# Two gated attention layers, then two mixer, cross-attention and MLP layers

A Trainium2 kernel in Tile, and a series of changes to it. Each change is traced through the code, then its result is given.

The kernel keeps the activations feature-major in eight resident `x` tiles of 128 by 512 and runs everything as an unrolled Python trace. Each fp32 operand of `mm3` is split into an F32R `hi` and a remainder `lo`, and `mm3` adds three TensorE products into PSUM. `unit` streams weights through two `raw`, two `whi` and two `wlo` slots, ScalarE makes the `hi` copies and the exponentials, VectorE the remainders and elementwise work, and GpSimd the power in `rstd_tm`. The closing steps of a `Norm` are deferred as hooks that `tick` runs between matmul groups. Tile derives the waits between accesses to a tile from the reads and writes of the tiles and hands out the slots of each tag in the order of first writes.

## The inputs

The reference program's inputs, by name, type and shape:

~~~text
x: float32 [1, 512, 1024]
norm_g: float32 [2, 1024]
w_in: float32 [2, 1024, 6660]
b_forget: float32 [2, 4]
sinks: float32 [2, 6]
w_br_a: float32 [2, 256, 1024]
w_br_b: float32 [2, 384, 1024]
w_br_c: float32 [2, 384, 1024]
w_out: float32 [2, 1024, 1024]
final_norm_g: float32 [1024]
mem_2: float32 [1, 256, 1024]
rel_bias_2: float32 [32, 4]
mem_norm_g_2: float32 [1024]
norm_mix_g_2: float32 [2, 1024]
norm_xattn_g_2: float32 [2, 1024]
norm_mlp_g_2: float32 [2, 1024]
final_norm_g_2: float32 [1024]
ab_w_in_2: float32 [1, 1024, 2048]
ab_w_out_2: float32 [1, 1024, 1024]
lambda_q1_2: float32 [1, 64]
lambda_k1_2: float32 [1, 64]
lambda_q2_2: float32 [1, 64]
lambda_k2_2: float32 [1, 64]
subln_g_2: float32 [1, 128]
pool_w_2: float32 [1, 4, 128, 128]
pool_scale_2: float32 [1, 512]
conv_w_in_2: float32 [1, 1024, 3072]
conv_w_2: float32 [1, 3, 1024]
conv_w_out_2: float32 [1, 1024, 1024]
xattn_wq_2: float32 [2, 1024, 1024]
xattn_wkv_2: float32 [2, 1024, 2048]
xattn_wo_2: float32 [2, 1024, 1024]
mlp_w1_2: float32 [2, 1024, 4096]
mlp_w2_2: float32 [2, 4096, 1024]
~~~

## The kernel

This version passes the check below.

~~~python
import math
from contextlib import ExitStack
import numpy as np
import concourse.bass as bass
import concourse.tile as tile
from concourse import mybir
from concourse._compat import with_exitstack
F32 = mybir.dt.float32
F32R = mybir.dt.float32r
BF16 = mybir.dt.bfloat16
F16 = mybir.dt.float16
AF = mybir.ActivationFunctionType
ALU = mybir.AluOpType
AX = mybir.AxisListType
PSUM = bass.MemoryType.PSUM
DRAM = bass.MemoryType.DRAM
P = 128
S = 512
D = 1024
KC = D // P
NT = S // P
EPS = 1e-6
NEG = -(2.0 ** 100)
BUFS = dict(raw=2, whi=2, wlo=2, xhi=8, xlo=8, y=16, mg=16, qk=8, P0=2, P1=2, P2=2, P3=2, pth=2, ptl=2,
            gt=4, yt=1, nt=3, sz=2, RB=2, small=16, wide=5)
class Norm:
    def __init__(self, kr, x, g, n=S):
        self.kr, self.x, self.g, self.n = kr, x, g, n
        self.acc = None
        self.hi, self.lo = [None] * KC, [None] * KC
    def chunk(self, k):
        kr, nc, n = self.kr, self.kr.nc, self.n
        xk = self.x[k]
        if self.g is not None:
            gk = self.g[:, k:k + 1]
            hi = kr.tl("xhi", F32R)
            lo = kr.tl("xlo", F32R)
            nc.scalar.activation(hi[:, :n], xk, AF.Identity, scale=gk)
            nc.vector.scalar_tensor_tensor(lo[:, :n], xk, gk, hi[:, :n].bitcast(F32), op0=ALU.mult, op1=ALU.subtract)
            self.hi[k], self.lo[k] = hi, lo
        if self.acc is None:
            self.acc = kr.tl("nt")
            nc.scalar.activation(self.acc[:, :n], xk, AF.Square)
        else:
            sq = kr.tl("nt")
            nc.scalar.activation(sq[:, :n], xk, AF.Square)
            nc.vector.tensor_tensor(self.acc[:, :n], self.acc[:, :n], sq[:, :n], op=ALU.add)
    def finish(self, row=True, square=False):
        self.steps = [self.per_token] + [self.per_row] * (row or square)
        self.keep_row, self.square = row, square
        self.kr.hooks = list(self.steps)
        return self
    def per_token(self):
        self._rs = self.kr.rstd_tm(self.acc, self.n, 1.0 / D)
    def per_row(self):
        kr, n = self.kr, self.n
        ps = kr.row_form(self._rs, n)
        self._RB = kr.tl("RB")
        kr.nc.scalar.copy(self._RB[:, :n], ps[:, :n])
        if self.square:
            self._RB2 = kr.tl("RB")
            kr.nc.vector.tensor_tensor(self._RB2[:, :n], self._RB[:, :n], self._RB[:, :n], op=ALU.mult)
    @property
    def rs(self):
        while not hasattr(self, "_rs"):
            self.kr.tick()
        return self._rs
    @property
    def RB(self):
        while not hasattr(self, "_RB"):
            self.kr.tick()
        return self._RB
    @property
    def RB2(self):
        while not hasattr(self, "_RB2"):
            self.kr.tick()
        return self._RB2
class JointNorm(Norm):
    def __init__(self, kr, x, gf, g):
        both = kr.cpool.tile([P, KC], F32, name="g_joint")
        kr.nc.vector.tensor_tensor(both, gf, g, op=ALU.mult)
        super().__init__(kr, x, both)
        self.gf, self.acc2 = gf, None
    def chunk(self, k):
        kr, nc = self.kr, self.kr.nc
        super().chunk(k)
        gk = self.gf[:, k:k + 1]
        if self.acc2 is None:
            self.acc2 = kr.tl("nt")
            nc.scalar.activation(self.acc2, self.x[k], AF.Square, scale=gk)
        else:
            sq = kr.tl("nt")
            nc.scalar.activation(sq, self.x[k], AF.Square, scale=gk)
            nc.vector.tensor_tensor(self.acc2, self.acc2, sq, op=ALU.add)
    def per_token(self):
        kr, nc = self.kr, self.kr.nc
        self.rs1 = kr.rstd_tm(self.acc, S, 1.0 / D)
        r2, rs = kr.sm(NT), kr.sm(NT)
        nc.vector.tensor_tensor(r2, self.rs1, self.rs1, op=ALU.mult)
        nc.vector.tensor_tensor(rs, self.rs1, kr.rstd_tm(self.acc2, S, 1.0 / D, r2), op=ALU.mult)
        self._rs = rs
    def per_row(self):
        kr, nc = self.kr, self.kr.nc
        super().per_row()
        ps = kr.row_form(self.rs1, S)
        RB = kr.tl("RB")
        nc.scalar.copy(RB, ps)
        for k in range(KC):
            nc.vector.scalar_tensor_tensor(self.x[k], self.x[k], self.gf[:, k:k + 1], RB, op0=ALU.mult, op1=ALU.mult)
class Kernel:
    def __init__(self, ctx, tc, t, out):
        self.ctx, self.tc, self.nc, self.t, self.out = ctx, tc, tc.nc, t, out
        self.pool = ctx.enter_context(tc.tile_pool(name="work", bufs=1))
        self.cpool = ctx.enter_context(tc.tile_pool(name="const", bufs=1))
        self.ps = ctx.enter_context(tc.tile_pool(name="ps", bufs=1, space=PSUM))
        self.dram = ctx.enter_context(tc.tile_pool(name="dram", bufs=1, space=DRAM))
        self.n = 0
        self.hooks = []
        self.ahead = []
    def tick(self):
        if self.hooks:
            self.hooks.pop(0)()
    def tl(self, tag, dt=F32, shape=(P, S)):
        self.n += 1
        return self.pool.tile(list(shape), dt, tag=tag, name=f"{tag}_{self.n}", bufs=BUFS[tag])
    def sm(self, w):
        self.n += 1
        tag, full = ("small", 4) if w <= 4 else ("wide", 16)
        return self.pool.tile([P, full], F32, tag=tag, name=f"sm_{self.n}", bufs=BUFS[tag])[:, :w]
    def psum(self, tag):
        self.n += 1
        return self.ps.tile([P, S], F32, tag=tag, name=f"ps_{tag}_{self.n}", bufs=dict(acc=4, s=2, t=1, o=1)[tag])
    def const(self, name, dt=F32, pool=None):
        ap = self.t[name]
        c = (pool or self.cpool).tile(list(ap.shape), F32, name=f"c_{name}")
        self.nc.sync.dma_start(c, ap)
        if dt == F32:
            return c
        return self.recast(name, c, dt, pool)
    def recast(self, name, src, dt, pool=None):
        c = (pool or self.cpool).tile([src.shape[0], src.shape[1]], dt, name=f"cc_{name}")
        self.nc.vector.tensor_copy(c, src)
        return c
    def const_via_tmp(self, name, dt, pool=None):
        ap = self.t[name]
        n = ap.shape[1]
        tmp = self.tl("gt")
        self.nc.sync.dma_start(tmp[:ap.shape[0], :n], ap)
        return self.recast(name, tmp[:ap.shape[0], :n], dt, pool)
    def consts(self):
        nc = self.nc
        self.ident = self.const("ident")
        self.identR = self.recast("identR", self.ident, F32R)
        self.identB = self.recast("identB", self.ident, BF16)
        self.flipR = self.const_via_tmp("flip", F32R)
        self.ones = self.cpool.tile([P, P], F32, name="ones")
        nc.vector.memset(self.ones, 1.0)
        self.mhalf = self.cpool.tile([P, 4], F32, name="mhalf")
        nc.gpsimd.memset(self.mhalf, -0.5)
    def g(self, name):
        o, w = VEC[name]
        return self.vec[:, o:o + w]
    def load(self, ap):
        raw = self.tl("raw", F32, (P, D))
        self.nc.sync.dma_start(raw[:, :ap.shape[-1]], ap)
        return raw
    def unit(self, ap):
        nc, f = self.nc, ap.shape[-1]
        raw = self.ahead.pop(0) if self.ahead else self.load(ap)
        hi = self.tl("whi", F32R, (P, D))
        lo = self.tl("wlo", F32R, (P, D))
        nc.scalar.copy(hi[:, :f], raw[:, :f])
        nc.vector.tensor_tensor(lo[:, :f], raw[:, :f], hi[:, :f].bitcast(F32), op=ALU.subtract)
        return hi, lo
    def mm3(self, ps, lh, ll, rh, rl, start, stop):
        mm = self.nc.tensor.matmul
        mm(ps, lh, rh, start=start, stop=False)
        mm(ps, lh, rl, start=False, stop=False)
        mm(ps, ll, rh, start=False, stop=stop)
    def fm_into(self, ps, hi, lo, xh, xl, ks, n=S, start=True, stop=True, w0=0):
        for i, k in enumerate(ks):
            c = slice((k - w0) * P, (k - w0 + 1) * P)
            self.mm3(ps[:, :n], hi[:, c], lo[:, c], xh[k][:, :n], xl[k][:, :n],
                     start and i == 0, stop and i == len(ks) - 1)
    def fm(self, ap, xh, xl, ks=tuple(range(KC)), n=S):
        hi, lo = self.unit(ap)
        ps = self.psum("acc")
        self.fm_into(ps, hi, lo, xh, xl, ks, n)
        self.tick()
        return ps
    def tm(self, aps, xh, xl, ncol, nt=NT, between=None):
        acc = [self.psum("acc") for _ in range(nt)]
        k = 0
        for u in range(aps.shape[0]):
            hi, lo = self.unit(aps[u])
            for j in range(2):
                c = slice(j * ncol, (j + 1) * ncol)
                for i in range(nt):
                    q = slice(i * P, (i + 1) * P)
                    self.mm3(acc[i][:, :ncol], xh[k][:, q], xl[k][:, q], hi[:, c], lo[:, c], k == 0, k == KC - 1)
                k += 1
            if between is not None:
                between(u)
            elif u > 1:
                self.tick()
        return acc
    def split(self, src, tag_hi, tag_lo, scale=None, n=S):
        nc = self.nc
        hi = self.tl(tag_hi, F32R)
        lo = self.tl(tag_lo, F32R)
        self.split_into(hi[:, :n], lo[:, :n], src, scale)
        return hi, lo
    def split_into(self, hi, lo, src, scale=None):
        nc = self.nc
        if scale is None:
            nc.scalar.copy(hi, src)
            nc.vector.tensor_tensor(lo, src, hi.bitcast(F32), op=ALU.subtract)
        else:
            nc.scalar.activation(hi, src, AF.Identity, scale=scale)
            nc.vector.scalar_tensor_tensor(lo, src, scale, hi.bitcast(F32), op0=ALU.mult, op1=ALU.subtract)
    def rstd_tm(self, acc, n, scale, times=None):
        nc, nt = self.nc, n // P
        ps = self.psum("t")
        for i in range(nt):
            nc.tensor.matmul(ps[:, i:i + 1], acc[:, i * P:(i + 1) * P], self.ones[:, 0:1], start=i == 0, stop=i == nt - 1)
        v = self.sm(nt)
        if times is None:
            nc.vector.tensor_scalar(v, ps[:, :nt], scale, EPS, op0=ALU.mult, op1=ALU.add)
        else:
            nc.vector.scalar_tensor_tensor(v, ps[:, :nt], scale, times, op0=ALU.mult, op1=ALU.mult)
            nc.vector.tensor_scalar(v, v, EPS, None, op0=ALU.add)
        rs = self.sm(nt)
        nc.gpsimd.tensor_tensor(rs, v, self.mhalf[:, :nt], op=ALU.pow)
        return rs
    def row_form(self, rs, n):
        nc = self.nc
        d = self.tl("nt")
        for i in range(n // P):
            nc.vector.tensor_scalar(d[:, i * P:(i + 1) * P], self.ident, rs[:, i:i + 1], None, op0=ALU.mult)
        ps = self.psum("t")
        nc.tensor.matmul(ps[:, :n], self.ones, d[:, :n], start=True, stop=True)
        return ps
    def residual(self, k, ps, nm, scale=None):
        nc = self.nc
        if scale is None:
            nc.vector.tensor_tensor(self.x[k], self.x[k], ps, op=ALU.add)
        else:
            t = self.tl("gt")
            nc.vector.tensor_tensor(t, ps, scale, op=ALU.mult)
            nc.vector.tensor_tensor(self.x[k], self.x[k], t, op=ALU.add)
        if nm is not None:
            nm.chunk(k)
    def causal_tile(self, i, rows, qh, ql, kh, kl, extra, tag=None):
        nc, mm = self.nc, self.nc.tensor.matmul
        n = P * (i + 1)
        q = slice(i * P, (i + 1) * P)
        ps = self.psum("s")
        mm(ps[:, :n], qh[rows, q], kh[rows, :n], start=True, stop=False)
        mm(ps[:, :n], qh[rows, q], kl[rows, :n], start=False, stop=False)
        mm(ps[:, :n], ql[rows, q], kh[rows, :n], start=False, stop=False)
        ex = extra(i, n)
        for e, (lhsT, rhs, c) in enumerate(ex):
            mm(ps[:, c:n], lhsT, rhs, start=False, stop=e == len(ex) - 1)
        nm, den, r = self.sm(1), self.sm(1), self.sm(1)
        nc.vector.tensor_reduce(nm, ps[:, :n], axis=AX.X, op=ALU.max, negate=True)
        p = self.tl(tag) if tag else self.tl(f"P{i}", F32, (P, n))
        nc.scalar.activation(p[:, :n], ps[:, :n], AF.Exp, bias=nm, accum_out=den)
        nc.vector.reciprocal(r, den)
        return p, r
    def causal_probs(self, *args):
        pr = []
        for i in range(NT):
            p, r = self.causal_tile(i, *args)
            self.normalise(p, P * (i + 1), r)
            pr.append(p)
        return pr
    def normalise(self, p, n, r):
        self.nc.vector.tensor_scalar(p[:, :n], p[:, :n], r, None, op0=ALU.mult)
    def causal_pv(self, pr, vh, vl):
        nc = self.nc
        where = {}
        for grp in ((0,), (1, 3), (2,)):
            t = self.psum("t")
            o = 0
            for j in grp:
                where[j] = (len(where), o)
                for i in range(j, NT):
                    nc.tensor.transpose(t[:, o:o + P], pr[i][:, j * P:(j + 1) * P], self.ident)
                    o += P
            hi, lo = self.split(t[:, :o], "pth", "ptl", n=o)
            o = 0
            for j in grp:
                w = (NT - j) * P
                where[j] = (hi[:, o:o + w], lo[:, o:o + w])
                o += w
        ps = self.psum("o")
        for j in range(NT):
            hi, lo = where[j]
            self.mm3(ps[:, j * P:], vh(j), vl(j), hi, lo, j == 0, j == NT - 1)
        return ps
    def band_scores(self, rows, qh, ql, kh, kl, sink):
        nc, mm = self.nc, self.nc.tensor.matmul
        den, nm = self.sm(NT), self.sm(NT)
        pr, pss = [], []
        for i2 in range(2):
            ps = self.psum("s")
            pss.append(ps)
            for i in (2 * i2, 2 * i2 + 1):
                q = slice(i * P, (i + 1) * P)
                k0 = max(i - 1, 0) * P
                o = 2 * P * (i % 2) + (P if i == 0 else 0)
                e = 2 * P * (i % 2) + 2 * P
                mm(ps[:, o:e], qh[rows, q], kh[rows, k0:(i + 1) * P], start=True, stop=False)
                mm(ps[:, o:e], qh[rows, q], kl[rows, k0:(i + 1) * P], start=False, stop=False)
                mm(ps[:, o:e], ql[rows, q], kh[rows, k0:(i + 1) * P], start=False, stop=False)
                mm(ps[:, o:e], self.identB, self.bandB[:, (P if i == 0 else 0):], start=False, stop=True)
                nc.vector.tensor_reduce(nm[:, i:i + 1], ps[:, o:e], axis=AX.X, op=ALU.max, negate=True)
        nsk, sk = sink
        m = self.sm(NT)
        nc.vector.tensor_scalar(m, nm, nsk, None, op0=ALU.min)
        for i in range(NT):
            o = 2 * P * (i % 2) + (P if i == 0 else 0)
            e = 2 * P * (i % 2) + 2 * P
            if i % 2 == 0:
                p = self.tl("P3")
                pr.append(p)
            nc.scalar.activation(p[:, o:e], pss[i // 2][:, o:e], AF.Exp, bias=m[:, i:i + 1], accum_out=den[:, i:i + 1])
        es = self.sm(NT)
        nc.scalar.activation(es, m, AF.Exp, bias=sk)
        d2 = self.sm(NT)
        nc.vector.tensor_tensor(d2, den, es, op=ALU.add)
        r = self.sm(NT)
        nc.vector.reciprocal(r, d2)
        for i in range(NT):
            o = 2 * P * (i % 2) + (P if i == 0 else 0)
            e = 2 * P * (i % 2) + 2 * P
            p = pr[i // 2]
            nc.vector.tensor_scalar(p[:, o:e], p[:, o:e], r[:, i:i + 1], None, op0=ALU.mult)
        return pr
    def band_pv(self, pr, vh, vl):
        nc = self.nc
        def blk(i, j):
            o = 2 * P * (i % 2) + (P if j == i else 0)
            return pr[i // 2][:, o:o + P]
        got = {}
        for grp in ((0, 1), (2, 3)):
            t = self.psum("t")
            o = 0
            spans = []
            for j in grp:
                b = o
                for i in range(j, min(j + 2, NT)):
                    nc.tensor.transpose(t[:, o:o + P], blk(i, j), self.ident)
                    o += P
                spans.append((j, b, o))
            hi, lo = self.split(t[:, :o], "pth", "ptl", n=o)
            for j, b, e in spans:
                got[j] = (hi[:, b:e], lo[:, b:e])
        ps = self.psum("o")
        for c, j in enumerate((0, 2, 1, 3)):
            hi, lo = got[j]
            w = hi.shape[1]
            self.mm3(ps[:, j * P:j * P + w], vh(j), vl(j), hi, lo, c == 0, c == 3)
        return ps
    def z_gate(self, ap, nm):
        nc = self.nc
        ps = self.fm(ap, nm.hi, nm.lo)
        z = self.tl("gt")
        nc.vector.tensor_tensor(z, ps, nm.RB, op=ALU.mult)
        th = self.tl("gt")
        nc.scalar.activation(th, z, AF.Tanh, scale=0.5)
        sz = self.tl("sz")
        nc.vector.scalar_tensor_tensor(sz, th, 1.0, z, op0=ALU.add, op1=ALU.mult)
        return sz
    def qk_plain(self, ap, nm, scale):
        nc = self.nc
        ps = self.fm(ap, nm.hi, nm.lo)
        q = self.tl("gt")
        nc.vector.scalar_tensor_tensor(q, ps, scale, nm.RB, op0=ALU.mult, op1=ALU.mult)
        return self.split(q, "qk", "qk")
    def qk_rope(self, ap, nm, scale, cc, ss):
        nc = self.nc
        ps = self.fm(ap, nm.hi, nm.lo)
        raw = self.tl("gt")
        nc.scalar.copy(raw, ps)
        sw = self.tl("gt")
        for b in range(4):
            o = b ^ 1
            nc.sync.dma_start(sw[32 * b:32 * b + 32, :], raw[32 * o:32 * o + 32, :])
        nc.vector.scalar_tensor_tensor(raw, raw, scale, cc, op0=ALU.mult, op1=ALU.mult)
        nc.vector.scalar_tensor_tensor(sw, sw, scale, ss, op0=ALU.mult, op1=ALU.mult)
        nc.vector.tensor_tensor(raw, raw, sw, op=ALU.add)
        return self.split(raw, "qk", "qk")
    def gated(self, yt, ps, sz, r):
        rows = slice(64 * r, 64 * r + 64)
        self.nc.vector.tensor_tensor(yt[rows, :], ps[rows, :], sz[rows, :], op=ALU.mult)
    def first_layer(self, l, nm, nxt, cp):
        nc, t = self.nc, self.t
        wf, wa, wv = t["w_fm"][l], t["w_va"][l], t["w_vbc"][l]
        yh, yl = [None] * KC, [None] * KC
        def close(c, yt):
            yh[c], yl[c] = self.split(yt, "y", "y", scale=0.5)
        acc = self.tm(wa, nm.hi, nm.lo, 260)
        zf = self.sm(16)
        vah = [self.tl("mg", F32R) for _ in range(2)]
        val = [self.tl("mg", F32R) for _ in range(2)]
        for i in range(NT):
            rs = nm.rs[:, i:i + 1]
            nc.vector.scalar_tensor_tensor(zf[:, 4 * i:4 * i + 4], acc[i][:, 256:260], rs, self.bf[:, 4 * l:4 * l + 4],
                                           op0=ALU.mult, op1=ALU.add)
            c = slice(256 * (i % 2), 256 * (i % 2) + 256)
            self.split_into(vah[i // 2][:, c], val[i // 2][:, c], acc[i][:, :256], rs)
        def decay():
            az, e, lg, lf = self.sm(16), self.sm(16), self.sm(16), self.sm(16)
            nc.vector.scalar_tensor_tensor(az, zf, -1.0, zf, op0=ALU.mult, op1=ALU.min)
            nc.scalar.activation(e, az, AF.Exp)
            nc.scalar.activation(lg, e, AF.Ln, bias=1.0)
            nc.vector.scalar_tensor_tensor(lf, zf, 0.0, lg, op0=ALU.min, op1=ALU.subtract)
            ps = self.psum("acc")
            tri = self.tl("nt")
            nc.sync.dma_start(tri, t["tri"])
            for j in range(NT):
                nc.tensor.matmul(ps[0:4, j * P:], lf[:, 4 * j:4 * j + 4], tri[:, :S - j * P], start=j == 0, stop=j == NT - 1)
            crow = self.tl("RB", F32R)
            nc.vector.tensor_copy(crow, self.zero.to_broadcast([P, S]))
            for o in (0, 64):
                nc.scalar.copy(crow[o:o + 4, :], ps[0:4, :])
                nc.vector.tensor_tensor(crow[o + 32:o + 36, :], ps[0:4, :], crow[0:4, :].bitcast(F32), op=ALU.subtract)
            return crow
        for p in range(2):
            qh, ql = self.qk_plain(wf[p], nm, 0.125)
            kh, kl = self.qk_plain(wf[2 + p], nm, 1.0)
            sz = self.z_gate(wf[4 + p], nm)
            if p == 0:
                crow = decay()
            yt = self.tl("yt")
            for r in range(2):
                rows = slice(64 * r, 64 * r + 64)
                sel = self.sel[rows, p * P:(p + 1) * P]
                pr = self.causal_probs(
                    rows, qh, ql, kh, kl,
                    lambda i, n: [(sel, crow[rows, :n], 0), (self.identB, self.bandB[:, P:], n - P)])
                vc = lambda v: (lambda j: v[j // 2][:, 256 * (j % 2) + P * p:256 * (j % 2) + P * p + P])
                self.gated(yt, self.causal_pv(pr, vc(vah), vc(val)), sz, r)
            close(p, yt)
        cc, ss = self.tl("cs"), self.tl("cs")
        for c, name in ((cc, "rope_c"), (ss, "rope_s")):
            raw = self.tl("gt")
            nc.sync.dma_start(raw, t[name])
            nc.vector.tensor_tensor(c, raw, nm.RB, op=ALU.mult)
        acc = self.tm(wv, nm.hi, nm.lo, 512)
        vbh, vbl = [], []
        for i in range(NT):
            hi, lo = self.split(acc[i], "mg", "mg", scale=nm.rs[:, i:i + 1])
            vbh.append(hi)
            vbl.append(lo)
        for p in range(3):
            qh, ql = self.qk_rope(wf[6 + p], nm, 0.125, cc, ss)
            kh, kl = self.qk_rope(wf[9 + p], nm, 1.0, cc, ss)
            sz = self.z_gate(wf[12 + p], nm)
            yt = self.tl("yt")
            for r in range(2):
                pr = self.causal_probs(
                    slice(64 * r, 64 * r + 64), qh, ql, kh, kl,
                    lambda i, n: [(self.identR, self.mixh[:, S - n:], 0), (self.identH, self.mixl[:, S - n:], 0)])
                vc = lambda v: (lambda j: v[j][:, P * p:P * p + P])
                self.gated(yt, self.causal_pv(pr, vc(vbh), vc(vbl)), sz, r)
            close(2 + p, yt)
        kh, kl = self.qk_rope(wf[18], nm, 1.0, cc, ss)
        for p in range(3):
            qh, ql = self.qk_rope(wf[15 + p], nm, 0.125, cc, ss)
            sz = self.z_gate(wf[19 + p], nm)
            yt = self.tl("yt")
            for r in range(2):
                h = 6 * l + 3 * r + p
                sink = (self.nsink[:, h:h + 1], self.sink[:, h:h + 1])
                pr = self.band_scores(slice(64 * r, 64 * r + 64), qh, ql, kh, kl, sink)
                vc = lambda v: (lambda j: v[j][:, 384:512])
                self.gated(yt, self.band_pv(pr, vc(vbh), vc(vbl)), sz, r)
            close(5 + p, yt)
        if l == 1:
            self.hooks = self.mem_norm() + [self.even_prep]
        mh, ml = [], []
        for n in range(KC):
            ths = []
            for b in range(3):
                ps = self.fm(wf[22 + 8 * b + n], nm.hi, nm.lo)
                th = self.tl("gt")
                nc.vector.tensor_tensor(th, ps, nm.RB, op=ALU.mult)
                nc.scalar.activation(th, th, AF.Tanh, scale=0.5)
                ths.append(th)
            hi, lo = self.unit(t["w_br"][l, n])
            m = self.tl("yt")
            for b, ks in enumerate(((0, 1), (2, 3, 4), (5, 6, 7))):
                ps = self.psum("acc")
                self.fm_into(ps, hi, lo, yh, yl, ks)
                if b == 0:
                    nc.vector.scalar_tensor_tensor(m, ths[b], 1.0, ps, op0=ALU.add, op1=ALU.mult)
                else:
                    nc.vector.scalar_tensor_tensor(ths[b], ths[b], 1.0, ps, op0=ALU.add, op1=ALU.mult)
                    nc.vector.tensor_tensor(m, m, ths[b], op=ALU.add)
            hi, lo = self.split(m, "mg", "mg", scale=0.5)
            mh.append(hi)
            ml.append(lo)
        for n in range(KC):
            self.residual(n, self.fm(t["w_out"][l, n], mh, ml), nxt)
    def first_block(self):
        nc, t = self.nc, self.t
        with self.tc.tile_pool(name="first", bufs=1) as cp:
            self.p1 = cp
            self.n0 = self.pool
            nm = Norm(self, self.x, self.g("norm_g0"))
            for k in range(KC):
                nm.chunk(k)
            nm.finish()
            self.joint = JointNorm(self, self.x, self.g("final_norm_g"), self.g("norm_mix0"))
            self.zero = cp.tile([P, 1], F32, name="zero")
            nc.vector.memset(self.zero, 0.0)
            self.sel = self.const_via_tmp("sel", F32R, cp)
            self.bandB = self.const_via_tmp("band", BF16, cp)
            m = self.tl("gt")
            nc.sync.dma_start(m, t["mix"])
            self.mixh = cp.tile([P, S], F32R, name="mixh")
            self.mixl = cp.tile([P, S], F16, name="mixl")
            self.split_into(self.mixh, self.mixl, m)
            self.identH = self.recast("identH", self.ident, F16, cp)
            self.bf = cp.tile([P, 8], F32, name="bf")
            nc.sync.dma_start(self.bf, t["b_forget"].to_broadcast([P, 8]))
            self.sink = cp.tile([P, 12], F32, name="sink")
            nc.sync.dma_start(self.sink, t["sinks"].to_broadcast([P, 12]))
            self.nsink = cp.tile([P, 12], F32, name="nsink")
            nc.vector.tensor_scalar(self.nsink, self.sink, -1.0, None, op0=ALU.mult)
            for l in range(2):
                nxt = Norm(self, self.x, self.g("norm_g1")) if l == 0 else self.joint
                self.first_layer(l, nm, nxt, cp)
                nm = nxt.finish()
        return nm
    def second_block(self, nm):
        nc, t = self.nc, self.t
        for l in range(2):
            nxt = Norm(self, self.x, self.g(f"norm_x{l}"))
            mem = (self.even if l == 0 else self.odd)(nm, nxt)
            nm = nxt.finish(row=False)
            nxt = Norm(self, self.x, self.g(f"norm_mlp{l}"))
            self.cross(l, nm, nxt, mem)
            nm = nxt.finish(square=True)
            nxt = Norm(self, self.x, self.g("norm_mix1") if l == 0 else None)
            self.mlp(l, nm, nxt)
            nm = nxt.finish(square=l == 0)
        gf = self.g("final_norm_g2")
        for k in range(KC):
            o = self.tl("gt")
            nc.vector.scalar_tensor_tensor(o, self.x[k], gf[:, k:k + 1], nm.RB, op0=ALU.mult, op1=ALU.mult)
            nc.sync.dma_start(self.out[k], o)
    def mem_norm(self):
        nc = self.nc
        got = {}
        def sums(ks):
            for k in ks:
                m = self.tl("cs")
                nc.sync.dma_start(m[:, :256], self.t["mem"][k])
                if k == 0:
                    got["acc"] = self.tl("nt")
                    nc.scalar.activation(got["acc"][:, :256], m[:, :256], AF.Square)
                else:
                    acc = got["acc"][:, :256]
                    nc.scalar.activation(m[:, :256], m[:, :256], AF.Square)
                    nc.vector.tensor_tensor(acc, acc, m[:, :256], op=ALU.add)
        def per_token():
            got["rs"] = self.rstd_tm(got["acc"], 256, 1.0 / D)
        def per_row():
            ps = self.row_form(got["rs"], 256)
            self.RBm = self.cpool.tile([P, 256], F32, name="RBm")
            nc.scalar.copy(self.RBm, ps[:, :256])
        return [lambda: sums((0, 1)), lambda: sums((2, 3)), lambda: sums((4, 5)), lambda: sums((6, 7)),
                per_token, per_row]
    def mem_halves(self, tag):
        nc, M = self.nc, 256
        mh, ml = [], []
        for k in range(KC):
            if k % 2 == 0:
                hi, lo = self.tl(tag, F32R), self.tl(tag, F32R)
            m = self.tl("cs")
            nc.sync.dma_start(m[:, :M], self.t["mem"][k])
            nc.vector.scalar_tensor_tensor(m[:, :M], m[:, :M], self.g("mem_norm_g")[:, k:k + 1], self.RBm,
                                           op0=ALU.mult, op1=ALU.mult)
            c = slice(M * (k % 2), M * (k % 2) + M)
            self.split_into(hi[:, c], lo[:, c], m[:, :M])
            mh.append(hi[:, c])
            ml.append(lo[:, c])
        return mh, ml
    def mem_values(self, l, g, mem, between=None):
        acc = self.tm(self.t["xv"][l, g], *mem, 512, nt=2, between=between)
        return [self.split(acc[j], "mg", "mg") for j in range(2)]
    def lam(self, init):
        nc = self.nc
        lv = self.tl("nt")
        nc.sync.dma_start(lv[:, :256], self.t["lams"].to_broadcast([P, 256]))
        sc, ds = self.sm(2), []
        for i in range(2):
            nc.vector.tensor_tensor(lv[:, 128 * i:128 * i + 64], lv[:, 128 * i:128 * i + 64],
                                    lv[:, 128 * i + 64:128 * i + 128], op=ALU.mult)
            nc.vector.tensor_reduce(sc[:, i:i + 1], lv[:, 128 * i:128 * i + 64], axis=AX.X, op=ALU.add)
        e = self.sm(2)
        nc.scalar.activation(e, sc, AF.Exp)
        nl = self.cpool.tile([P, 1], F32, name="nlam")
        nc.vector.tensor_tensor(nl, e[:, 1:2], e[:, 0:1], op=ALU.subtract)
        nc.vector.tensor_scalar(nl, nl, -init, None, op0=ALU.add)
        return nl
    def even_prep(self):
        nc, t = self.nc, self.t
        init = 0.8 - 0.6 * math.exp(-0.3 * 0)
        nlam = self.lam(init)
        sg = self.cpool.tile([P, 1], F32, name="sg")
        nc.vector.tensor_scalar(sg, self.g("subln_g"), 1.0 - init, None, op0=ALU.mult)
        rb, oh, never = self.p1.tile([32, 4], F32, name="rb"), self.tl("nt"), self.tl("nt")
        nc.sync.dma_start(rb, t["rel_bias"])
        nc.sync.dma_start(oh[0:32, :], t["onehot"])
        nc.vector.memset(never[0:4, :P], NEG)
        bd = self.dram.tile([4, S + P], F32, name="bd")
        nc.sync.dma_start(bd[:, S:], never[0:4, :P])
        def rows():
            ps = self.psum("t")
            nc.tensor.matmul(ps[0:4, :], rb, oh[0:32, :], start=True, stop=True)
            brow = self.tl("nt")
            nc.scalar.copy(brow[0:4, :], ps[0:4, :])
            nc.sync.dma_start(bd[:, :S], brow[0:4, :])
        self.nlam, self.sg, self.bd = nlam, sg, bd
        self.hooks.insert(0, rows)
    def even(self, nm, nxt):
        nc, t = self.nc, self.t
        wf = t["ab_fm"]
        nlam, sg, bd = self.nlam, self.sg, self.bd
        acc = self.tm(t["ab_v"], nm.hi, nm.lo, 512)
        vh, vl = [], []
        for i in range(NT):
            hi, lo = self.split(acc[i], "mg", "mg", scale=nm.rs[:, i:i + 1])
            vh.append(hi)
            vl.append(lo)
        yh, yl = [None] * KC, [None] * KC
        proj = {}
        def project(h):
            row = bd[h:h + 1, 0:1]
            toe = self.tl("nt")
            nc.sync.dma_start(toe, bass.AP(tensor=row.tensor, offset=row.offset, ap=[[1, P], [1, S]]))
            th, tl = self.split(toe, "cs", "cs")
            proj[h] = self.qk_plain(wf[h], nm, 0.125) + self.qk_plain(wf[4 + h], nm, 1.0) + (th, tl)
        def probs(h):
            qh, ql, kh, kl, th, tl = proj[h]
            ex = lambda i, n: [(self.flipR, th[:, S - n:], 0), (self.flipR, tl[:, S - n:], 0)]
            pr = []
            for i in range(NT):
                n = P * (i + 1)
                p2, r2 = self.causal_tile(i, slice(64, 128), qh, ql, kh, kl, ex, "yt")
                nc.vector.tensor_scalar(p2[:, :n], p2[:, :n], r2, nlam, op0=ALU.mult, op1=ALU.mult)
                p1, r1 = self.causal_tile(i, slice(0, 64), qh, ql, kh, kl, ex)
                nc.vector.scalar_tensor_tensor(p1[:, :n], p1[:, :n], r1, p2[:, :n], op0=ALU.mult, op1=ALU.add)
                pr.append(p1)
            return pr
        def values(h, pr):
            vc = lambda v: (lambda j: v[j][:, P * h:P * h + P])
            ps = self.causal_pv(pr, vc(vh), vc(vl))
            o, sq = self.tl("sz"), self.tl("nt")
            nc.scalar.activation(sq, ps, AF.Square)
            nc.vector.tensor_copy(o, ps)
            return o, sq
        def subln(h, o, rs):
            ps = self.row_form(rs, S)
            nc.vector.scalar_tensor_tensor(o, o, sg, ps, op0=ALU.mult, op1=ALU.mult)
            yh[h], yl[h] = self.split(o, "y", "y")
        def pool_in(g):
            w = 2 << g
            ps = self.fm(wf[8 + g], nm.hi, nm.lo)
            u = self.pad()
            nc.vector.tensor_tensor(u[:, 16:], ps, nm.RB, op=ALU.mult)
            s = u
            for e in range(g + 1):
                s2 = self.pad("sz")
                nc.vector.tensor_tensor(s2[:, 16:], s[:, 16:], s[:, 16 - (1 << e):16 + S - (1 << e)], op=ALU.add)
                s = s2
            p = self.tl("gt")
            nc.vector.scalar_tensor_tensor(p, s[:, 16:], 1.0 / w, u[:, 16:], op0=ALU.mult, op1=ALU.subtract)
            ed = self.sm(w - 1)
            nc.vector.tensor_tensor(ed, s[:, 16:15 + w], self.g("inv")[:, :w - 1], op=ALU.mult)
            nc.vector.tensor_tensor(p[:, :w - 1], ed, u[:, 16:15 + w], op=ALU.subtract)
            return self.split(p, "y", "y")
        def pool_out(g, ph, pl):
            hi, lo = self.unit(t["pool_w"][g])
            ps = self.psum("acc")
            self.mm3(ps, hi[:, :P], lo[:, :P], ph, pl, True, True)
            yh[4 + g], yl[4 + g] = self.split(ps, "y", "y", scale=self.g("pool_scale")[:, g:g + 1])
        project(0)
        for h in range(4):
            pr = probs(h)
            if h < 3:
                project(h + 1)
            pooled = [pool_in(g) for g in ((), (0,), (1,), (2, 3))[h]]
            o, sq = values(h, pr)
            for g, pair in zip(((), (0,), (1,), (2, 3))[h], pooled):
                pool_out(g, *pair)
            subln(h, o, self.rstd_tm(sq, S, 1.0 / P))
        mem = self.mem_halves("mg")
        for n in range(KC):
            self.residual(n, self.fm(t["ab_out"][n], yh, yl, ks=(4, 5, 0, 1, 2, 6, 7, 3)), nxt)
        return mem
    def pad(self, tag="pad"):
        self.n += 1
        u = (self.p2 if tag == "pad" else self.pool).tile([P, 16 + S], F32, tag=tag, name=f"pad_{self.n}", bufs=2)
        self.nc.vector.memset(u[:, :16], 0.0)
        return u
    def odd(self, nm, nxt):
        nc, t = self.nc, self.t
        wf = t["conv_fm"]
        cw = self.g("conv_w")
        yh, yl = [], []
        for n in range(KC):
            ps = self.fm(wf[KC + n], nm.hi, nm.lo)
            c = self.tl("gt")
            nc.scalar.copy(c, ps)
            ps = self.fm(wf[2 * KC + n], nm.hi, nm.lo)
            z = self.pad()
            nc.vector.tensor_tensor(c, c, nm.RB2, op=ALU.mult)
            nc.vector.tensor_tensor(z[:, 16:], ps, c, op=ALU.mult)
            y = self.tl("gt")
            nc.scalar.activation(y, z[:, 14:14 + S], AF.Identity, scale=cw[:, n:n + 1])
            for tap in (1, 2):
                nc.vector.scalar_tensor_tensor(y, z[:, 14 + tap:14 + tap + S], cw[:, KC * tap + n:KC * tap + n + 1], y,
                                               op0=ALU.mult, op1=ALU.add)
            ps = self.fm(wf[n], nm.hi, nm.lo)
            nc.vector.tensor_tensor(y, y, nm.RB, op=ALU.mult)
            nc.vector.tensor_tensor(y, y, ps, op=ALU.mult)
            hi, lo = self.split(y, "y", "y")
            yh.append(hi)
            yl.append(lo)
        mem = self.mem_halves("mg")
        for n in range(KC):
            self.residual(n, self.fm(t["conv_out"][n], yh, yl), nxt)
        return mem
    def cross(self, l, nm, nxt, mem):
        nc, t, mm = self.nc, self.t, self.nc.tensor.matmul
        M = 256
        rs16 = None
        mh, ml = mem
        yh, yl = [None] * KC, [None] * KC
        for h in range(4):
            if h % 2 == 0:
                v = self.mem_values(l, h // 2, mem)
            q = []
            kh, kl = self.tl("qk", F32R), self.tl("qk", F32R)
            for d in range(2):
                n = 2 * h + d
                q.append(self.split(self.fm(t["xq"][l, n], nm.hi, nm.lo), "qk", "qk"))
                ps = self.fm(t["xk"][l, n], mh, ml, n=M)
                self.split_into(kh[:, M * d:M * d + M], kl[:, M * d:M * d + M], ps[:, :M])
            if rs16 is None:
                rs16 = self.sm(NT)
                nc.vector.tensor_scalar(rs16, nm.rs, 1.0 / 16.0, None, op0=ALU.mult)
            den, nx, b = self.sm(NT), self.sm(NT), self.sm(NT)
            pr = []
            for i2 in range(2):
                ps = self.psum("s")
                for i in (0, 1):
                    qs = slice((2 * i2 + i) * P, (2 * i2 + i + 1) * P)
                    for d in range(2):
                        ks = slice(M * d, M * d + M)
                        self.mm3(ps[:, M * i:M * i + M], q[d][0][:, qs], q[d][1][:, qs], kh[:, ks], kl[:, ks],
                                 d == 0, d == 1)
                c = slice(2 * i2, 2 * i2 + 2)
                nc.vector.tensor_reduce(nx[:, c], ps.rearrange("p (a b) -> p a b", a=2), axis=AX.X, op=ALU.max,
                                        negate=True)
                nc.vector.tensor_tensor(b[:, c], nx[:, c], rs16[:, c], op=ALU.mult)
                p = self.tl("P3")
                for i in (0, 1):
                    a = 2 * i2 + i
                    nc.scalar.activation(p[:, M * i:M * i + M], ps[:, M * i:M * i + M], AF.Exp, bias=b[:, a:a + 1],
                                         scale=rs16[:, a:a + 1], accum_out=den[:, a:a + 1])
                pr.append(p)
            r = self.sm(NT)
            nc.vector.reciprocal(r, den)
            for a in range(NT):
                ps_ = pr[a // 2][:, M * (a % 2):M * (a % 2) + M]
                nc.vector.tensor_scalar(ps_, ps_, r[:, a:a + 1], None, op0=ALU.mult)
            pt = []
            for j in range(2):
                tp = self.psum("t")
                for a in range(NT):
                    o = M * (a % 2) + P * j
                    nc.tensor.transpose(tp[:, a * P:(a + 1) * P], pr[a // 2][:, o:o + P], self.ident)
                pt.append(self.split(tp, "pth", "ptl"))
            for d in range(2):
                ps = self.psum("o")
                c = slice(M * (h % 2) + P * d, M * (h % 2) + P * d + P)
                for j in range(2):
                    self.mm3(ps, v[j][0][:, c], v[j][1][:, c], pt[j][0], pt[j][1], j == 0, j == 1)
                yh[2 * h + d], yl[2 * h + d] = self.split(ps, "y", "y")
        for n in range(KC):
            self.residual(n, self.fm(t["xo"][l, n], yh, yl), nxt)
    def mlp(self, l, nm, nxt):
        nc, t = self.nc, self.t
        for part in range(2):
            ah, al = [], []
            for n in range(16):
                ps = self.fm(t["w1"][l, 16 * part + n], nm.hi, nm.lo)
                r = self.tl("gt")
                nc.scalar.activation(r, ps, AF.Relu)
                nc.vector.tensor_tensor(r, r, r, op=ALU.mult)
                hi, lo = self.split(r, "y", "mg")
                ah.append(hi)
                al.append(lo)
            for n in range(KC):
                ps = self.psum("acc")
                for q in range(2):
                    hi, lo = self.unit(t["w2"][l, n, 2 * part + q])
                    self.fm_into(ps, hi, lo, ah[8 * q:], al[8 * q:], range(8), start=q == 0, stop=q == 1)
                self.residual(n, ps, nxt if part == 1 else None, scale=nm.RB2)
VEC = {}
@with_exitstack
def body(ctx, tc, t, out):
    kr = Kernel(ctx, tc, t, out)
    nc = tc.nc
    BUFS["cs"] = 2
    kr.vec = kr.const("vec")
    kr.x = []
    for k in range(KC):
        xk = kr.cpool.tile([P, S], F32, name=f"x{k}")
        nc.sync.dma_start(xk, t["x"][k])
        kr.x.append(xk)
        if k in (0, 2, 4):
            kr.ahead.append(kr.load(t["w_va"][0, k // 2]))
    kr.consts()
    nm = kr.first_block()
    if STOP == 1:
        for k in range(KC):
            nc.sync.dma_start(out[k], kr.x[k])
        return
    kr.p2 = ctx.enter_context(tc.tile_pool(name="second", bufs=1))
    kr.second_block(nm)
STOP = 0
def _fm(w):
    k, n = w.shape
    return np.ascontiguousarray(w.reshape(k // P, P, n // P, P).transpose(2, 1, 0, 3)).reshape(n // P, P, k)
def _tm(w):
    k, n = w.shape
    return np.ascontiguousarray(w.reshape(k // 256, 2, P, n).transpose(0, 2, 1, 3)).reshape(k // 256, P, 2 * n)
def _col(v):
    return np.ascontiguousarray(v.reshape(-1, P).T)
def _bucket(n):
    small = n < 16
    nf = np.maximum(n, 1).astype(np.float32)
    large = 16 + (np.log(nf / np.float32(16)) / np.float32(math.log(8.0)) * np.float32(16)).astype(np.int32)
    return np.where(small, n, np.minimum(large, 31))
def _shape_tables():
    r = np.arange(P)
    c = {}
    c["ident"] = np.eye(P, dtype=np.float32)
    c["flip"] = np.ascontiguousarray(np.eye(P, dtype=np.float32)[::-1])
    dist = r[:, None] - r[None, :]
    c["band"] = np.concatenate([np.where(dist < 0, 0.0, NEG), np.where(dist >= 0, 0.0, NEG)], 1).astype(np.float32)
    dist = r[:, None] + 384 - np.arange(S)[None, :]
    cnt = (dist <= 128).astype(int) + (dist % 4 == 0) + (dist % 16 == 0)
    cnt = np.where(dist >= 0, cnt, 0)
    c["mix"] = np.where(cnt > 0, np.log(np.maximum(cnt, 1).astype(np.float64)), NEG).astype(np.float32)
    c["tri"] = (r[:, None] <= np.arange(S)[None, :]).astype(np.float32)
    sel = np.zeros((P, 2, P), np.float32)
    for h in range(4):
        for o in (0, 32):
            sel[64 * (h % 2) + o + h, h // 2] = -1.0
    c["sel"] = sel.reshape(P, 2 * P)
    pos = np.arange(S, dtype=np.float32)
    inv = np.float32(10000.0) ** (-np.arange(0, 64, 2, dtype=np.float32) / np.float32(64))
    ang = (pos[:, None] * inv[None, :]).astype(np.float32)
    co, si = np.cos(ang).T, np.sin(ang).T
    c["rope_c"] = np.concatenate([co, co, co, co], 0).astype(np.float32)
    c["rope_s"] = np.concatenate([-si, si, -si, si], 0).astype(np.float32)
    b = _bucket(511 - np.arange(S))
    oh = np.zeros((32, S), np.float32)
    oh[b, np.arange(S)] = 1.0
    c["onehot"] = oh
    return c
def _layout(i):
    a = {k: np.asarray(v) for k, v in i.items()}
    t = _shape_tables()
    t["x"] = np.ascontiguousarray(a["x"][0].T).reshape(KC, P, S)
    t["mem"] = np.ascontiguousarray(a["mem_2"][0].T).reshape(KC, P, 256)
    pairs = [0, 3, 1, 4, 2, 5]
    hc = lambda o: [w[:, o + 64 * h:o + 64 * h + 64] for h in pairs]
    fm, va, vbc, br = [], [], [], []
    for l in range(2):
        w = a["w_in"][l]
        cols = [w[:, 0:512], w[:, 772:1028], w[:, 1028:1796], w[:, 2180:2564]]
        cols += hc(2564) + [w[:, 2948:3076]] + hc(3204) + [w[:, 3588:6660]]
        fm.append(_fm(np.concatenate(cols, 1)))
        va.append(_tm(w[:, 512:772]))
        vbc.append(_tm(np.concatenate([w[:, 1796:2180], w[:, 3076:3204]], 1)))
        wc = a["w_br_c"][l]
        br.append(_fm(np.concatenate([a["w_br_a"][l], a["w_br_b"][l]] + [wc[64 * h:64 * h + 64] for h in pairs], 0)))
    t["w_fm"], t["w_va"], t["w_vbc"], t["w_br"] = np.stack(fm), np.stack(va), np.stack(vbc), np.stack(br)
    t["w_out"] = np.stack([_fm(w) for w in a["w_out"]])
    t["b_forget"] = a["b_forget"].reshape(1, 8)
    t["sinks"] = a["sinks"].reshape(1, 12)
    w = a["ab_w_in_2"][0]
    t["ab_fm"] = _fm(np.concatenate([w[:, 0:1024], w[:, 1536:2048]], 1))
    t["ab_v"] = _tm(w[:, 1024:1536])
    t["ab_out"] = _fm(a["ab_w_out_2"][0])
    t["pool_w"] = a["pool_w_2"][0]
    t["rel_bias"] = a["rel_bias_2"]
    t["lams"] = np.concatenate([a[f"lambda_{n}_2"][0] for n in ("q1", "k1", "q2", "k2")]).reshape(1, 256)
    t["conv_fm"] = _fm(a["conv_w_in_2"][0])
    t["conv_out"] = _fm(a["conv_w_out_2"][0])
    t["xq"] = np.stack([_fm(w) for w in a["xattn_wq_2"]])
    t["xk"] = np.stack([_fm(w[:, :1024]) for w in a["xattn_wkv_2"]])
    t["xv"] = np.stack([np.stack([_tm(w[:, 1024:1536]), _tm(w[:, 1536:])]) for w in a["xattn_wkv_2"]])
    t["xo"] = np.stack([_fm(w) for w in a["xattn_wo_2"]])
    t["w1"] = np.stack([_fm(w) for w in a["mlp_w1_2"]])
    t["w2"] = np.stack([np.ascontiguousarray(
        w.reshape(4, KC, P, KC, P).transpose(3, 0, 2, 1, 4)).reshape(KC, 4, P, D) for w in a["mlp_w2_2"]])
    vec = dict(norm_g0=_col(a["norm_g"][0]), norm_g1=_col(a["norm_g"][1]), final_norm_g=_col(a["final_norm_g"]),
               norm_mix0=_col(a["norm_mix_g_2"][0]), norm_mix1=_col(a["norm_mix_g_2"][1]),
               norm_x0=_col(a["norm_xattn_g_2"][0]), norm_x1=_col(a["norm_xattn_g_2"][1]),
               norm_mlp0=_col(a["norm_mlp_g_2"][0]), norm_mlp1=_col(a["norm_mlp_g_2"][1]),
               final_norm_g2=_col(a["final_norm_g_2"]), mem_norm_g=_col(a["mem_norm_g_2"]),
               subln_g=_col(a["subln_g_2"][0]), pool_scale=_col(a["pool_scale_2"][0]),
               conv_w=np.concatenate([_col(a["conv_w_2"][0][j]) for j in range(3)], 1),
               inv=np.tile(np.float32(1) / np.arange(1, 17, dtype=np.float32), (P, 1)))
    o = 0
    for k, v in vec.items():
        VEC[k] = (o, v.shape[1])
        o += v.shape[1]
    t["vec"] = np.concatenate(list(vec.values()), 1)
    return t
def kernel(**inputs):
    import concourse.bacc as _bacc
    import concourse.tile as _tile
    from concourse import mybir as _mybir
    from concourse.bass_utils import run_bass_kernel_spmd as _run
    nc = _bacc.Bacc("TRN2", target_bir_lowering=False, num_devices=1)
    arrays, args = {}, {}
    for name, a in _layout(inputs).items():
        a = np.ascontiguousarray(a)
        arrays[f"in_{name}_dram"] = a
        args[name] = nc.dram_tensor(f"in_{name}_dram", a.shape, _mybir.dt.from_np(a.dtype), kind="ExternalInput").ap()
    out = nc.dram_tensor("out_0_dram", (KC, P, S), _mybir.dt.from_np(np.dtype("float32")), kind="ExternalOutput").ap()
    with _tile.TileContext(nc) as tc:
        body(tc, args, out)
    r = _run(nc, [arrays], core_ids=[0])
    got = r.results[0]["out_0_dram"]
    return np.ascontiguousarray(got.reshape(D, S).T).reshape(1, S, D)
~~~

## The check

Each version is built for the chip and then run in the instruction-level simulator with its race detector on. The run must end, and the outputs must be finite and agree with the reference within bounds. A version can fail by a data race (a PSUM bank conflict among them), a semaphore race, a deadlock, NaN or inf, wrong values, a read of memory that it has not written, or a refusal by the build. The simulator fills memory that was never written with NaN and refuses most reads of bytes that still belong to an earlier tile. Tile gives a tile its slot at its first write; tiles of one tag take their slots in the order in which the code first writes them, while other ready work may be reordered; a deadlock over slots is found when the kernel is built.

## Change 1, to the kernel above

~~~diff
--- before.py
+++ after.py
@@ -675,7 +675,7 @@
             nc.vector.tensor_tensor(u[:, 16:], ps, nm.RB, op=ALU.mult)
             s = u
             for e in range(g + 1):
-                s2 = self.pad("sz")
+                s2 = self.pad()
                 nc.vector.tensor_tensor(s2[:, 16:], s[:, 16:], s[:, 16 - (1 << e):16 + S - (1 << e)], op=ALU.add)
                 s = s2
             p = self.tl("gt")
@@ -703,9 +703,9 @@
         for n in range(KC):
             self.residual(n, self.fm(t["ab_out"][n], yh, yl, ks=(4, 5, 0, 1, 2, 6, 7, 3)), nxt)
         return mem
-    def pad(self, tag="pad"):
+    def pad(self):
         self.n += 1
-        u = (self.p2 if tag == "pad" else self.pool).tile([P, 16 + S], F32, tag=tag, name=f"pad_{self.n}", bufs=2)
+        u = self.p2.tile([P, 16 + S], F32, tag="pad", name=f"pad_{self.n}", bufs=3)
         self.nc.vector.memset(u[:, :16], 0.0)
         return u
     def odd(self, nm, nxt):
~~~

`pool_in` takes its running-sum tiles from the `pad` tag of the `second` pool instead of from `sz`, and `pad` goes from two slots to three. Two things are to be checked: whether three `pad` slots cover `u`, `s` and `s2` while all are live, and whether the `second` pool with three `pad` slots fits in the SBUF left beside `work` and `const`.

For `g = 0` the loop makes one sum tile, so `u` and `s2` are live. From `g = 1` on, the add reads `s` and writes `s2` while `u` is still needed by the subtract into `p`: three tiles. After that add nothing reads the old `s`, so its slot serves the next `s2`, and `g = 3` needs no fourth. Three slots cover `pool_in`.

A pad tile is 528 F32 values, 2112 bytes, so `second` asks for 3 × 2112 = 6336 bytes, 6.1875 KiB per partition. In `work`, `sz` is now two 2 KiB slots. The large tags come to 182 KiB, and `small` and `wide` add 832 bytes at 32-byte padding: 182.81 KiB. `const` holds 16 KiB of `x` and 3.91 KiB of tables.

Together that is 202.72 KiB. The Trainium skill's SBUF page leaves about 208 KiB usable, so some 5.3 KiB remain, although `first` is already closed. The pool opened as `second` in `body` cannot be placed.

Verdict: the build refuses it.

Result: the version was refused by the build.

~~~text
ValueError: Not enough space for pool "second" with 6.1875 kb per partition, max_allocated=0 in MemoryType.SB. There was 5.125 kb per partition left
  Pool allocated at kernel.py:836
  line 944, in kernel: body(tc, args, out)
~~~

## Change 2, to the kernel above

~~~diff
--- before.py
+++ after.py
@@ -675,7 +675,7 @@
             nc.vector.tensor_tensor(u[:, 16:], ps, nm.RB, op=ALU.mult)
             s = u
             for e in range(g + 1):
-                s2 = self.pad("sz")
+                s2 = self.pad()
                 nc.vector.tensor_tensor(s2[:, 16:], s[:, 16:], s[:, 16 - (1 << e):16 + S - (1 << e)], op=ALU.add)
                 s = s2
             p = self.tl("gt")
~~~

`pool_in` takes its running-sum tiles from the two-slot `pad` tag that also holds `u`, instead of from `sz`. Two things are to be checked: whether the two `pad` slots cover every tile among `u`, `s` and `s2` that is live at once for each `g`, and whether `sz`, now sized by its remaining users, still holds what `z_gate` and `values` write.

For `g = 0` the tiles are `u` and one `s2`, which fill the two slots and are freed when `p` is finished. For `g = 1`, reached at `h = 2`, `range(g + 1)` runs twice: `u` holds one slot, the first `s2` the other, and the second `s2` asks for a third.

That tile's first write is the memset in `pad`, which waits for a slot. The first `s2` is released only after the add of `e = 1`, and that add writes the second `s2`, which has no slot yet. `u` is released only after the subtracts that form `p`, and these read the second `s2` as `s`. Both holders wait on work behind the waiting memset, two slots against three live tiles, so the circle is closed.

At the second place, `z_gate` and `values` each make a [128, 512] F32 tile of 2048 bytes, which is now the size of an `sz` slot, and each writes only that width. `sz` holds; the kernel stops on `pad`.

Verdict: it deadlocks.

Result: the version deadlocked.

~~~text
DeadlockException: Deadlock detected!
Tile pad_2144_9592 (needed by I-9593, InstMemset from kernel.py::709) is waiting for a slot of tag 'pad' of pool 'second' (bufs=2); all of that tag's slots are held by pad_2142_9586, pad_2143_9589.
Tile cs_2272_9993 (needed by I-9994, InstDMACopy from kernel.py::584) is waiting for a slot of tag 'cs' of pool 'work' (bufs=2); all of that tag's slots are held by cs_2122_9477, cs_2123_9478.
Tile whi_2227_9847 (needed by I-9849, InstTensorCopy from kernel.py::172) is waiting for a slot of tag 'whi' of pool 'work' (bufs=2); all of that tag's slots are held by whi_2162_9648, whi_2215_9795.
Tile raw_2257_9956 (needed by I-9957, InstDMACopy from kernel.py::165) is waiting for a slot of tag 'raw' of pool 'work' (bufs=2); all of that tag's slots are held by raw_2226_9845, raw_2251_9942.
[cut]
~~~

## Change 3, to the kernel above

~~~diff
--- before.py
+++ after.py
@@ -29,6 +29,9 @@
         self.acc = None
         self.hi, self.lo = [None] * KC, [None] * KC
     def chunk(self, k):
+        self.halves(k)
+        self.sums(k)
+    def halves(self, k):
         kr, nc, n = self.kr, self.kr.nc, self.n
         xk = self.x[k]
         if self.g is not None:
@@ -38,6 +41,9 @@
             nc.scalar.activation(hi[:, :n], xk, AF.Identity, scale=gk)
             nc.vector.scalar_tensor_tensor(lo[:, :n], xk, gk, hi[:, :n].bitcast(F32), op0=ALU.mult, op1=ALU.subtract)
             self.hi[k], self.lo[k] = hi, lo
+    def sums(self, k):
+        kr, nc, n = self.kr, self.kr.nc, self.n
+        xk = self.x[k]
         if self.acc is None:
             self.acc = kr.tl("nt")
             nc.scalar.activation(self.acc[:, :n], xk, AF.Square)
@@ -81,9 +87,9 @@
         kr.nc.vector.tensor_tensor(both, gf, g, op=ALU.mult)
         super().__init__(kr, x, both)
         self.gf, self.acc2 = gf, None
-    def chunk(self, k):
+    def sums(self, k):
         kr, nc = self.kr, self.kr.nc
-        super().chunk(k)
+        super().sums(k)
         gk = self.gf[:, k:k + 1]
         if self.acc2 is None:
             self.acc2 = kr.tl("nt")
@@ -116,7 +122,7 @@
         self.dram = ctx.enter_context(tc.tile_pool(name="dram", bufs=1, space=DRAM))
         self.n = 0
         self.hooks = []
-        self.ahead = []
+        self.ahead, self.cut = [], []
     def tick(self):
         if self.hooks:
             self.hooks.pop(0)()
@@ -165,6 +171,8 @@
         self.nc.sync.dma_start(raw[:, :ap.shape[-1]], ap)
         return raw
     def unit(self, ap):
+        if self.cut and not self.ahead:
+            return self.cut.pop(0)
         nc, f = self.nc, ap.shape[-1]
         raw = self.ahead.pop(0) if self.ahead else self.load(ap)
         hi = self.tl("whi", F32R, (P, D))
@@ -511,7 +519,11 @@
             self.n0 = self.pool
             nm = Norm(self, self.x, self.g("norm_g0"))
             for k in range(KC):
-                nm.chunk(k)
+                nm.halves(k)
+                if k in (0, 2):
+                    self.cut.append(self.unit(t["w_va"][0, k // 2]))
+            for k in range(KC):
+                nm.sums(k)
             nm.finish()
             self.joint = JointNorm(self, self.x, self.g("final_norm_g"), self.g("norm_mix0"))
             self.zero = cp.tile([P, 1], F32, name="zero")
@@ -820,12 +832,15 @@
     nc = tc.nc
     BUFS["cs"] = 2
     kr.vec = kr.const("vec")
+    kr.mhalf = kr.cpool.tile([P, 4], F32, name="mhalf")
+    nc.gpsimd.memset(kr.mhalf, -0.5)
+    nc.scalar.activation(kr.sm(4), kr.mhalf, AF.Exp)
     kr.x = []
     for k in range(KC):
         xk = kr.cpool.tile([P, S], F32, name=f"x{k}")
         nc.sync.dma_start(xk, t["x"][k])
         kr.x.append(xk)
-        if k in (0, 2, 4):
+        if k in (0, 2):
             kr.ahead.append(kr.load(t["w_va"][0, k // 2]))
     kr.consts()
     nm = kr.first_block()
~~~

`chunk` is split into `halves` and `sums`, two `w_va` units are converted early into `cut`, and `body` gains an early `mhalf` and an Exp activation. Two things are to be checked: whether `unit` hands `tm` the `w_va` halves in order with `whi` and `wlo` slots still held, and whether the `mhalf` made again in `consts` can take its slot in `cpool`.

`ahead` holds `w_va[0, 0]` and `w_va[0, 1]`. In `first_block` the call at `k = 0` finds `cut` empty; the call at `k = 2` finds `cut` filled but `ahead` not yet empty. Neither meets the new test, so both convert, filling the two `whi` and two `wlo` slots. Nothing else calls `unit` before the first `tm`, whose `u = 0` and `u = 1` pop `cut` in that order. At `u = 2` both lists are empty, so `aps[2]` is loaded, and its `whi` waits only for the matmuls of `u = 0`, already traced. `JointNorm` now overrides `sums`, and the inherited `chunk` runs `halves` and then that override.

The early `mhalf` has two accessors, its memset and the Exp. `consts` rebinds `self.mhalf`, so no later instruction reads the early tile, and its slot is free once the Exp ends. If the shared name puts both tiles in one slot, the second memset takes it then; if not, `const` grows by 32 bytes and, with 182.94 KiB of `work` and 4.97 KiB of `first`, the total is 207.84 KiB, within the about 208 KiB usable. Either way the second memset fills all four columns with -0.5 for `rstd_tm`. The Exp output takes one of 16 `small` slots, has no reader, and is released after its write.

Verdict: it passes the check.

Result: the version passed the check.

## Change 4, to the kernel above

~~~diff
--- before.py
+++ after.py
@@ -462,7 +462,7 @@
             for r in range(2):
                 pr = self.causal_probs(
                     slice(64 * r, 64 * r + 64), qh, ql, kh, kl,
-                    lambda i, n: [(self.identR, self.mixh[:, S - n:], 0), (self.identH, self.mixl[:, S - n:], 0)])
+                    lambda i, n: [(self.identR, self.mixh[:, S - n:], 0), (self.identR, self.mixl[:, S - n:], 0)])
                 vc = lambda v: (lambda j: v[j][:, P * p:P * p + P])
                 self.gated(yt, self.causal_pv(pr, vc(vbh), vc(vbl)), sz, r)
             close(2 + p, yt)
~~~

The matmul that adds `mixl` to the scores in the second causal branch takes `identR` as its stationary operand instead of `identH`. Two things are to be checked: whether a matmul may pair the F32R `identR` with the F16 `mixl`, and whether that product adds the values of `mixl` unchanged to the scores in `ps`.

Inside `causal_tile` the first three matmuls pair `qh` and `ql` with `kh` and `kl`, all F32R. `extra` then gives two pairs. The first is `identR` with `mixh`, both F32R. The second is now `identR`, cast by `recast("identR", self.ident, F32R)` to four bytes an element, with `mixl`, made as `cp.tile([P, S], F16, name="mixl")`, two bytes an element.

A matmul with a 32-bit operand must have both operands of one dtype. The kernel keeps an identity for each case: `identR` beside `mixh`, `identB` beside the BF16 `bandB`, and `identH`, cast to F16, for `mixl`. The changed line breaks that pairing, and the builder meets it when it traces `mm(ps[:, c:n], lhsT, rhs, ...)` with `e = 1`, at layer 0, `p = 0`, `r = 0`, `i = 0`.

As to the values, an identity holds a single 1 per column, so its product is one entry of `mixl` plus zeros. That arithmetic is never reached, because the instruction is refused while the kernel is being traced.

Verdict: the build refuses it.

Result: the version was refused by the build.

~~~text
AssertionError: matmul: lhsT has dtype dt.float32r and rhs dt.float16; when either input is float32 or float32r both must have the same dtype (the compiler back end fails NEFF generation with NCC_IBIR034 "Mixing of 32-bit and non-32-bit Matmult inputs not supported"); tensor_copy one operand into a tile of the other's dtype
  line 535, in first_block: self.first_layer(l, nm, nxt, cp)
  line 463, in first_layer: pr = self.causal_probs(
  line 273, in causal_probs: p, r = self.causal_tile(i, *args)
  line 263, in causal_tile: mm(ps[:, c:n], lhsT, rhs, start=False, stop=e == len(ex) - 1)
~~~
